# A change to a kernel

A Trainium2 kernel in Tile. Each change is traced through the code before it is run; then its result is given, and at the end why.

## The inputs

From the reference program:

~~~python
D_MODEL = 2048
BATCH = 1
SEQ = 512
DEPTH = 1
HEAD_DIM = 128
D_ATTN = D_MODEL // 2
N_ATTN_HEADS = D_ATTN // HEAD_DIM
D_GMLP = D_MODEL - D_ATTN
N_GMLP_HEADS = D_GMLP // HEAD_DIM
D_MIX = D_ATTN + D_GMLP
CHUNK = 128
Q_BLOCK = 128
D_FF = 4 * D_MODEL
D_IN_PROJ = 3 * D_ATTN + N_ATTN_HEADS + 2 * D_GMLP
EPS = 1e-6
kernel_name = "hymba_fox_gmlp_hybrid_block"
_first_inputs = setup_inputs
_narrow_inputs = setup_inputs
~~~

The reference program's inputs, by name, type and shape:

~~~text
x: float32 [1, 512, 2048]
norm_mix_g: float32 [1, 2048]
w_in: float32 [1, 2048, 5128]
b_f: float32 [1, 8]
gmlp_ln_g: float32 [1, 1024]
gmlp_ln_b: float32 [1, 1024]
w_s: float32 [1, 8, 128, 128]
b_s: float32 [1, 8, 128]
attn_out_g: float32 [1, 1024]
gmlp_out_g: float32 [1, 1024]
w_out: float32 [1, 2048, 2048]
norm_ffn_g: float32 [1, 2048]
w_ff1: float32 [1, 2048, 8192]
w_ff2: float32 [1, 8192, 2048]
norm_final_g: float32 [2048]
~~~

## The kernel

This version passes the check below.

~~~python
import math
import concourse.bass as bass
from concourse import mybir
from concourse.masks import make_identity
from concourse._compat import with_exitstack
F32 = mybir.dt.float32
F32R = mybir.dt.float32r
BF16 = mybir.dt.bfloat16
AF = mybir.ActivationFunctionType
ALU = mybir.AluOpType
AX = mybir.AxisListType
PE = mybir.EngineType.PE
P = 128
D = 2048
S = 512
NT = S // P
KT = D // P
DA = 1024
H = 8
DFF = 8192
NU = DFF // 512
EPS = 1e-6
GELU_C = math.sqrt(2.0 / math.pi)
GELU_B = 0.044715
MASKED = -1.0e30
G_MIX, G_OUT, G_FFN, B_S, B_F = 0, 16, 32, 48, 56
AHEAD = 3
@with_exitstack
def hybrid_block(ctx, tc, xT, win, wf_in, wout, w1, w2, cols_in, ln_in, ws_in, gf_in, out):
    nc = tc.nc
    const = ctx.enter_context(tc.tile_pool(name="const", bufs=1))
    xs_pool = ctx.enter_context(tc.tile_pool(name="xs_pool", bufs=32))
    raw_pool = ctx.enter_context(tc.tile_pool(name="raw_pool", bufs=4))
    w_pool = ctx.enter_context(tc.tile_pool(name="w_pool", bufs=4))
    s8_pool = ctx.enter_context(tc.tile_pool(name="s8_pool", bufs=10))
    t2_pool = ctx.enter_context(tc.tile_pool(name="t2_pool", bufs=8))
    sm = ctx.enter_context(tc.tile_pool(name="sm", bufs=4))
    ps_mm = ctx.enter_context(tc.tile_pool(name="ps_mm", bufs=6, space=bass.MemoryType.PSUM))
    ps_ax = ctx.enter_context(tc.tile_pool(name="ps_ax", bufs=1, space=bass.MemoryType.PSUM))
    ctx.enter_context(tc.manual_schedule(engines={PE}))
    def s8(name, dtype=F32):
        return s8_pool.tile([P, 4, 512], dtype, tag="s8", name=name)
    def t2(name, dtype=F32):
        return t2_pool.tile([P, 512], dtype, tag="t2", name=name)
    def mm(name):
        return ps_mm.tile([P, 512], F32, tag="mm", name=name)
    def ax(name, which=0):
        return ps_ax.tile([P, 512], F32, tag=f"ax{which}", name=name)
    def f(ap):
        return ap.bitcast(F32)
    warm = t2("warm").bitcast(BF16)[:, 0:512]
    nc.vector.memset(warm, 0.0)
    nc.scalar.copy(sm.tile([P, 1], F32, tag="r", name="act_warm"), warm[:, 0:1])
    ident = const.tile([P, P], F32, name="ident")
    make_identity(nc, ident)
    ident_r = const.tile([P, P], F32R, name="ident_r")
    nc.vector.tensor_copy(ident_r, ident)
    ones_r = const.tile([P, P], F32R, name="ones_r")
    nc.gpsimd.memset(f(ones_r), 1.0)
    neg_half = const.tile([P, 1], F32, name="neg_half")
    nc.gpsimd.memset(neg_half, -0.5)
    one_col = const.tile([P, 1], F32, name="one_col")
    nc.gpsimd.memset(one_col, 1.0)
    mask = const.tile([P, P], F32, name="mask")
    nc.gpsimd.memset(mask, 0.0)
    nc.gpsimd.affine_select(out=mask, in_=mask, pattern=[[-1, P]], compare_op=ALU.is_ge,
                            fill=MASKED, base=0, channel_multiplier=1)
    cols = const.tile([P, 57], F32, name="cols")
    pwarm = ax("pwarm")
    for _ in range(12):
        nc.tensor.matmul(pwarm, lhsT=warm[:, 0:P], rhs=warm, start=True, stop=True)
    xh = [xs_pool.tile([P, 512], F32R, tag="xs", name=f"xh{k}") for k in range(KT)]
    xl = [xs_pool.tile([P, 512], F32R, tag="xs", name=f"xl{k}") for k in range(KT)]
    ss1 = const.tile([P, 512], F32, tag="ssum", name="ss1")
    xr = [s8(f"xr{c}") for c in range(4)]
    nc.scalar.dma_start(out=cols, in_=cols_in)
    def load_x(k, n, eng=None):
        (eng or nc.sync).dma_start(out=xr[k // 4][:, k % 4:k % 4 + n, :], in_=xT[k:k + n].rearrange("k p c -> p k c"))
    def split_x(k):
        t = xr[k // 4][:, k % 4, :]
        nc.scalar.copy(xh[k], t)
        nc.vector.tensor_tensor(xl[k], t, f(xh[k]), ALU.subtract)
    def square_x(k):
        t = xr[k // 4][:, k % 4, :]
        if k == 0:
            nc.scalar.activation(ss1, t, AF.Square)
        else:
            nc.scalar.activation(t, t, AF.Square)
            nc.gpsimd.tensor_tensor(ss1, ss1, t, ALU.add)
    def inv_root(dst, src, n, m, eps=EPS):
        nc.vector.tensor_scalar(dst, src, 1.0 / n, eps, ALU.mult, ALU.add)
        nc.gpsimd.tensor_tensor(dst, dst, neg_half[:, 0:1].broadcast_to([P, m]), ALU.pow)
    def sum_inv_root(r, ss, n, name):
        pr = ax(f"pr_{name}", 1)
        for tb in range(NT):
            nc.tensor.matmul(pr[:, tb:tb + 1], lhsT=ss[:, tb * P:(tb + 1) * P], rhs=one_col,
                             start=True, stop=True)
        inv_root(r, pr[:, 0:NT], n, NT)
    def spread_parts(r, name):
        dg, dh, dl = t2(f"dg_{name}"), t2(f"dh_{name}", F32R), t2(f"dl_{name}", F32R)
        for tb in range(NT):
            nc.vector.tensor_scalar(dg[:, tb * P:(tb + 1) * P], ident, r[:, tb:tb + 1], None, ALU.mult)
        nc.scalar.copy(dh, dg)
        nc.vector.tensor_tensor(dl, dg, f(dh), ALU.subtract)
        return dh, dl
    def spread(dst, dh, dl, name):
        pb = ax(f"pb_{name}", 1)
        nc.tensor.matmul(pb, lhsT=ones_r, rhs=dh, start=True, stop=False)
        nc.tensor.matmul(pb, lhsT=ones_r, rhs=dl, start=False, stop=True)
        nc.vector.tensor_copy(dst, pb)
    def mm3(ps, ah, al, bh, bl, start, stop):
        nc.tensor.matmul(ps, lhsT=ah, rhs=bh, start=start, stop=False)
        nc.tensor.matmul(ps, lhsT=ah, rhs=bl, start=False, stop=False)
        nc.tensor.matmul(ps, lhsT=al, rhs=bh, start=False, stop=stop)
    def split_w(raw, gcol, name, pool, tags):
        wh = pool.tile([P, 512], F32R, tag=tags[0], name=f"wh_{name}")
        wl = pool.tile([P, 512], F32R, tag=tags[1], name=f"wl_{name}")
        if gcol is None:
            nc.scalar.copy(wh, raw)
            nc.vector.tensor_tensor(wl, raw, f(wh), ALU.subtract)
        else:
            g = cols[:, gcol:gcol + 1]
            nc.scalar.activation(wh, raw, AF.Copy, scale=g)
            nc.vector.scalar_tensor_tensor(wl, raw, g, f(wh), ALU.mult, ALU.subtract)
        return wh, wl
    def load_pair(src, name, parts=1):
        raw = raw_pool.tile([P, 2, 512], F32, tag="raw", name=f"raw_{name}")
        flat = raw.rearrange("p a b -> p (a b)")
        for i in range(parts):
            c = slice(i * 1024 // parts, (i + 1) * 1024 // parts)
            nc.sync.dma_start(out=flat[:, c], in_=src[:, c])
        return raw
    units = []
    def unit(name, src, piece, nk, gcol, act, feature_major, done, pre=None, split=None, post=None):
        units.append(dict(name=name, src=src, piece=piece, nk=nk, gcol=gcol, act=act,
                          feature_major=feature_major, done=done, pre=pre, split=split,
                          post=post))
    tasks = []
    def start_task(gen, wait=1):
        tasks.append([wait, gen])
    def tick():
        for t in list(tasks):
            t[0] -= 1
            if t[0] <= 0:
                try:
                    t[0] = next(t[1])
                except StopIteration:
                    tasks.remove(t)
    def run_units():
        steps = [(u, k) for u in units for k in range(u["nk"])]
        ready, raws = {}, {}
        def prepare(i):
            u, k = steps[i]
            if u["pre"]:
                u["pre"](k)
            if k % 2 == 0:
                raws[0] = load_pair(u["src"][u["piece"] + k // 2], f"{u['name']}_{k}", 2 if u["pre"] and i == 0 else 1)
            if u["split"]:
                u["split"](k)
            ready[i] = split_w(raws[0][:, k % 2, :], None if u["gcol"] is None else u["gcol"] + k,
                               f"{u['name']}_{k}", w_pool, ("wh", "wl"))
            if u["post"]:
                u["post"](k)
        n = 0
        for i, (u, k) in enumerate(steps):
            while n < len(steps) and n <= i + AHEAD:
                prepare(n)
                n += 1
            if k == 0:
                u["ps"] = [mm(f"ps_{u['name']}_{m}") for m in range(4)]
            wh, wl = ready.pop(i)
            ah, al = u["act"](k)
            for m in range(4):
                c = slice(m * P, (m + 1) * P)
                first, last = k == 0, k == u["nk"] - 1
                if u["feature_major"]:
                    mm3(u["ps"][m], wh[:, c], wl[:, c], ah, al, first, last)
                else:
                    mm3(u["ps"][m], ah[:, c], al[:, c], wh, wl, first, last)
            if k == u["nk"] - 1:
                u["done"](u["ps"])
            tick()
        units.clear()
    def xact(k):
        return xh[k], xl[k]
    r1 = const.tile([P, NT], F32, name="r1")
    rB = const.tile([P, 512], F32, tag="rB", name="rB")
    def norm1_task():
        sum_inv_root(r1, ss1, D, "mix")
        parts = spread_parts(r1, "mix")
        yield 2
        spread(rB, *parts, "mix")
    v_half = {}
    def v_done(half):
        def done(ps):
            vh, vl = s8(f"vh{half}", F32R), s8(f"vl{half}", F32R)
            for tb in range(NT):
                r = r1[:, tb:tb + 1]
                nc.scalar.activation(vh[:, tb, :], ps[tb], AF.Copy, scale=r)
                nc.vector.scalar_tensor_tensor(vl[:, tb, :], ps[tb], r, f(vh[:, tb, :]), ALU.mult, ALU.subtract)
            v_half[half] = (vh, vl)
            if half == 0:
                gates()
        return done
    nFr = const.tile([P, 512], F32R, tag="nF", name="nFr")
    nFq = const.tile([P, NT, H], F32, name="nFq")
    gate = {}
    def gates_load():
        wf = t2("wf")[:, 0:P].rearrange("p (k c) -> p k c", c=H)
        nc.sync.dma_start(out=wf, in_=wf_in)
        gate["wf"], gate["wf2"] = wf, s8("wf2", F32R)
        nc.gpsimd.memset(gate["wf2"].bitcast(F32), 0.0)
        nc.gpsimd.memset(nFr.bitcast(F32), 0.0)
    def gates_prepare():
        wf_g = t2("wf_g")[:, 0:P].rearrange("p (k c) -> p k c", c=H)
        nc.vector.tensor_tensor(wf_g, gate["wf"], cols[:, 0:KT].unsqueeze(2).broadcast_to([P, KT, H]), ALU.mult)
        wf2_v = gate["wf2"].rearrange("p a b -> p (a b)").rearrange("p (k c) -> p k c", c=P)
        nc.scalar.copy(wf2_v[:, :, 0:H], wf_g)
        nc.vector.tensor_tensor(wf2_v[:, :, 32:32 + H], wf_g, f(wf2_v[:, :, 0:H]), ALU.subtract)
        gate["w"] = wf2_v
    def gates():
        pz = ax("pz")
        for k in range(KT):
            nc.tensor.matmul(pz, lhsT=gate["w"][:, k, :], rhs=xh[k], start=(k == 0), stop=False)
            nc.tensor.matmul(pz, lhsT=gate["w"][:, k, :], rhs=xl[k], start=False, stop=(k == KT - 1))
        start_task(gates_task(pz))
    def gates_task(pz):
        zf = t2("zf")
        nc.vector.tensor_copy(zf, pz)
        dup = t2("dup")[:, 0:P]
        nc.gpsimd.memset(dup, 0.0)
        for a in (0, 32):
            nc.vector.tensor_copy(dup[0:64, a:a + H], ident[0:64, 0:H])
            nc.vector.tensor_tensor(dup[0:64, a:a + H], dup[0:64, a:a + H], ident[0:64, 32:32 + H], ALU.add)
        yield 3
        pz2 = ax("pz2", 1)
        nc.tensor.matmul(pz2, lhsT=dup, rhs=zf, start=True, stop=True)
        z = t2("z")
        nc.vector.tensor_tensor(z, pz2, rB, ALU.mult)
        nc.vector.tensor_scalar(z, z, cols[:, B_F:B_F + 1], None, ALU.add)
        nlf, e = t2("nlf"), t2("e")
        nc.vector.tensor_scalar(nlf, z, 0.0, None, ALU.min)
        nc.vector.scalar_tensor_tensor(e, nlf, 2.0, z, ALU.mult, ALU.subtract)
        nc.scalar.activation(e, e, AF.Exp)
        nc.scalar.activation(e, e, AF.Ln, bias=one_col)
        nc.vector.tensor_tensor(nlf, e, nlf, ALU.subtract)
        nF, zero = t2("nF"), t2("zero")
        nc.gpsimd.memset(zero, 0.0)
        nc.vector.tensor_tensor_scan(nF, nlf, zero, 0.0, ALU.add, ALU.add)
        nFh = t2("nFh", F32R)
        nc.scalar.copy(nFh[0:64], nF[0:64])
        nc.scalar.copy(nFr[0:H], nF[0:H])
        nc.vector.tensor_tensor(nFr[32:32 + H], nF[32:32 + H], f(nFh[32:32 + H]), ALU.subtract)
        yield 4
        pF = ax("pF", 1)
        for tb in range(NT):
            nc.tensor.transpose(pF[:, tb * P:(tb + 1) * P], nF[:, tb * P:(tb + 1) * P], ident)
        nc.vector.tensor_copy(nFq, pF.rearrange("p (t c) -> p t c", t=NT)[:, :, 0:H])
    qk = {}
    attnT = {}
    rA = const.tile([P, 512], F32, tag="nF", name="rA")
    attn_h, attn_l = [None] * 2, [None] * 2
    def qk_done(u):
        def done(ps):
            qkh, qkl = s8(f"qkh{u}", F32R), s8(f"qkl{u}", F32R)
            for m in range(4):
                t = t2(f"qkt{u}_{m}")
                nc.vector.scalar_tensor_tensor(t, ps[m], 1.0 / math.sqrt(128.0) if m < 2 else 1.0, rB,
                                               ALU.mult, ALU.mult)
                nc.scalar.copy(qkh[:, m, :], t)
                nc.vector.tensor_tensor(qkl[:, m, :], t, f(qkh[:, m, :]), ALU.subtract)
            qk[u] = (qkh, qkl)
            heads.append(2 * u)
            heads.append(2 * u + 1)
        return done
    heads = []
    def attention_task():
        for h in range(H):
            while not heads:
                yield 1
            heads.pop(0)
            start_task(head_task(h), 2)
            yield 8
    def head_task(h):
        i = h % 2
        hc = slice((h % 4) * P, (h % 4 + 1) * P)
        qkh, qkl = qk[h // 2]
        sel = sm.tile([P, P], F32R, tag="sel", name=f"sel{h}", bufs=2)
        nc.vector.tensor_tensor(sel, ident[:, h:h + 1].broadcast_to([P, P]),
                                ident[:, 32 + h:33 + h].broadcast_to([P, P]), ALU.add)
        pB = ax(f"pB{h}", 1)
        nc.tensor.matmul(pB, lhsT=sel, rhs=nFr, start=True, stop=True)
        nFk, nFm = t2(f"nFk{h}"), t2(f"nFm{h}")
        nc.scalar.copy(nFk, pB)
        nc.vector.tensor_tensor(nFm.rearrange("p (t c) -> p t c", c=P), pB.rearrange("p (t c) -> p t c", c=P),
                                mask.unsqueeze(1).broadcast_to([P, NT, P]), ALU.add)
        p = {}
        def scores(qb):
            n = (qb + 1) * P
            q = slice(qb * P, n)
            pS = ax(f"pS{h}_{qb}")
            mm3(pS[:, 0:n], qkh[:, i, q], qkl[:, i, q], qkh[:, 2 + i, 0:n], qkl[:, 2 + i, 0:n], True, True)
            p[qb] = t2(f"p{h}_{qb}")
            mx = sm.tile([P, 2], F32, tag="mx", name=f"mx{h}_{qb}")
            m = mx[:, 0:1]
            if qb:
                nc.vector.tensor_tensor_reduce(p[qb][:, 0:qb * P], pS[:, 0:qb * P], nFk[:, 0:qb * P], 1.0, -3.0e38,
                                               ALU.add, ALU.max, accum_out=m)
            nc.vector.tensor_tensor_reduce(p[qb][:, q], pS[:, q], nFm[:, q], 1.0, m if qb else -3.0e38,
                                           ALU.add, ALU.max, accum_out=mx[:, 1:2])
            nFc = nFq[:, qb, h:h + 1]
            nc.vector.tensor_scalar(m, mx[:, 1:2], nFc, None, ALU.subtract)
            nc.vector.tensor_scalar(m, m, -1.0, nFc, ALU.mult, ALU.subtract)
            rs = sm.tile([P, 1], F32, tag="rs", name=f"rs{h}_{qb}")
            nc.scalar.activation(p[qb][:, 0:n], p[qb][:, 0:n], AF.Exp, bias=m, accum_out=rs)
            nc.vector.reciprocal(rs, rs)
            nc.vector.tensor_scalar(p[qb][:, 0:n], p[qb][:, 0:n], rs, None, ALU.mult)
        def transposes(qb):
            q = slice(qb * P, (qb + 1) * P)
            pT = ax(f"pT{h}_{qb}", 1)
            for kb in range(qb + 1):
                nc.tensor.transpose(pT[:, kb * P:(kb + 1) * P], p[qb][:, kb * P:(kb + 1) * P], ident)
            pTv = pT.rearrange("p (k c) -> p k c", c=P)[:, 0:qb + 1, :]
            nc.scalar.copy(pth[:, 0:qb + 1, q], pTv)
            nc.vector.tensor_tensor(ptl[:, 0:qb + 1, q], pTv, f(pth[:, 0:qb + 1, q]), ALU.subtract)
        scores(0)
        yield 1
        scores(1)
        yield 1
        scores(2)
        yield 1
        pth, ptl = s8(f"pth{h}", F32R), s8(f"ptl{h}", F32R)
        transposes(0)
        scores(3)
        yield 1
        transposes(1)
        yield 1
        transposes(2)
        yield 1
        transposes(3)
        yield 3
        vh, vl = v_half[h // 4]
        pO = ax(f"pO{h}", 1)
        for kb in range(NT):
            c = slice(kb * P, S)
            mm3(pO[:, c], vh[:, kb, hc], vl[:, kb, hc], pth[:, kb, c], ptl[:, kb, c], kb == 0, kb == NT - 1)
        if h % 4 == 0:
            attnT[h // 4] = s8(f"attnT{h // 4}")
        a = attnT[h // 4][:, h % 4, :]
        nc.scalar.copy(a, pO)
        if h == 0:
            attnT["ss"] = const.tile([P, 512], F32, tag="ssum", name="ssa")
            nc.gpsimd.tensor_tensor(attnT["ss"], a, a, ALU.mult)
        else:
            sq = t2(f"sqa{h}")
            nc.gpsimd.tensor_tensor(sq, a, a, ALU.mult)
            nc.gpsimd.tensor_tensor(attnT["ss"], attnT["ss"], sq, ALU.add)
        if h == H - 1:
            yield 3
            r = sm.tile([P, NT], F32, tag="rt", name="rt_attn")
            sum_inv_root(r, attnT["ss"], DA, "attn")
            parts = spread_parts(r, "attn")
            yield 5
            spread(rA, *parts, "attn")
    def attn_split_task():
        for c in range(2):
            attn_h[c], attn_l[c] = s8(f"ah{c}", F32R), s8(f"al{c}", F32R)
            for j in range(4):
                nc.scalar.copy(attn_h[c][:, j, :], attnT[c][:, j, :])
                nc.vector.tensor_tensor(attn_l[c][:, j, :], attnT[c][:, j, :], f(attn_h[c][:, j, :]), ALU.subtract)
                yield 1
    def gelu_take(ps, dst):
        for tb in range(NT):
            nc.scalar.activation(dst[:, tb, :], ps[tb], AF.Copy, scale=r1[:, tb:tb + 1])
    def gelu_twice(z, name):
        w = t2(f"w{name}")
        nc.scalar.activation(w, z, AF.Square)
        nc.vector.scalar_tensor_tensor(w, w, 1.0 / GELU_B, z, ALU.add, ALU.mult)
        nc.scalar.activation(w, w, AF.Tanh, scale=GELU_C * GELU_B)
        nc.vector.scalar_tensor_tensor(z, w, 1.0, z, ALU.add, ALU.mult)
    gv, gvh, gvl = {}, {}, {}
    bn = const.tile([P, NT, 2, 6], F32, name="bn")
    mv = const.tile([P, NT, 2], F32, name="mv")
    rstd = const.tile([P, NT], F32, name="rstd")
    gate_w = {}
    def spatial_weight(h):
        ws = sm.tile([P, P], F32, tag="sel", name=f"ws{h}", bufs=2)
        wsh = sm.tile([P, P], F32R, tag="wsh", name=f"wsh{h}", bufs=2)
        wsl = sm.tile([P, P], F32R, tag="wsl", name=f"wsl{h}", bufs=2)
        nc.gpsimd.dma_start(out=ws, in_=ws_in[h])
        nc.gpsimd.affine_select(out=ws, in_=ws, pattern=[[1, P]], compare_op=ALU.is_ge,
                                fill=0.0, base=0, channel_multiplier=-1)
        nc.scalar.copy(wsh, ws)
        nc.vector.tensor_tensor(wsl, ws, f(wsh), ALU.subtract)
        gate_w[h] = wsh, wsl
    def zv_done(c):
        def done(ps):
            gv[c] = s8(f"gv{c}")
            gelu_take(ps, gv[c])
            start_task(zv_task(c))
        return done
    def zv_task(c):
        if c == 0:
            gate_w["ln"] = s8("ln")
            nc.scalar.dma_start(out=gate_w["ln"], in_=ln_in.broadcast_to([P, 4, 512]))
        for tb in range(NT):
            gelu_twice(gv[c][:, tb, :], f"zv{c}_{tb}")
            nc.vector.bn_stats(bn[:, tb, c, :], gv[c][:, tb, :])
            yield 1
        if c == 0:
            return
        ln = gate_w["ln"]
        for tb in range(NT):
            nc.vector.bn_aggr(mv[:, tb, :], bn[:, tb, :, :].rearrange("p a b -> p (a b)"))
        inv_root(rstd.unsqueeze(2), mv[:, :, 1:2], 1.0, NT, 4.0 * EPS)
        yield 1
        for cc in range(2):
            gvh[cc], gvl[cc] = s8(f"gvh{cc}", F32R), s8(f"gvl{cc}", F32R)
            for tb in range(NT):
                g = gv[cc][:, tb, :]
                nc.vector.scalar_tensor_tensor(g, g, mv[:, tb, 0:1], ln[:, cc, :], ALU.subtract, ALU.mult)
                nc.vector.scalar_tensor_tensor(g, g, rstd[:, tb:tb + 1], ln[:, 2 + cc, :], ALU.mult, ALU.add)
                nc.scalar.copy(gvh[cc][:, tb, :], g)
                nc.vector.tensor_tensor(gvl[cc][:, tb, :], g, f(gvh[cc][:, tb, :]), ALU.subtract)
                yield 1
    ssg = const.tile([P, NT, 2], F32, name="ssg")
    rg = const.tile([P, NT], F32, name="rg")
    rG = const.tile([P, 512], F32, tag="rB", name="rG")
    gm_h, gm_l = [None] * 2, [None] * 2
    def zu_done(c):
        def done(ps):
            u = s8(f"u{c}")
            gelu_take(ps, u)
            start_task(mix_task(c, u))
        return done
    def mix_task(c, u):
        def mix(j):
            h = 4 * c + j
            hc = slice(j * P, (j + 1) * P)
            pm = ax(f"pm{h}").rearrange("p (t c) -> p t c", c=P)
            wsh, wsl = gate_w[h]
            mm3(pm, wsh, wsl, gvh[c][:, :, hc], gvl[c][:, :, hc], True, True)
            nc.vector.scalar_tensor_tensor(u[:, :, hc], pm, cols[:, B_S + h:B_S + h + 1], u[:, :, hc],
                                           ALU.add, ALU.mult)
        def turn(j):
            if j == 0:
                gm_h[c], gm_l[c] = s8(f"gh{c}", F32R), s8(f"gl{c}", F32R)
            pg = ax(f"pg{c}_{j}", 1 - j % 2)
            for tb in range(NT):
                nc.tensor.transpose(pg[:, tb * P:(tb + 1) * P], u[:, tb, j * P:(j + 1) * P], ident)
            nc.scalar.copy(gm_h[c][:, j, :], pg)
            nc.vector.tensor_tensor(gm_l[c][:, j, :], pg, f(gm_h[c][:, j, :]), ALU.subtract)
        for tb in range(NT):
            gelu_twice(u[:, tb, :], f"zu{c}_{tb}")
            spatial_weight(4 * c + tb) if tb < 2 else None
            yield 1
        yield 2
        mix(0)
        spatial_weight(4 * c + 2)
        yield 1
        mix(1)
        spatial_weight(4 * c + 3)
        yield 2
        mix(2)
        yield 1
        mix(3)
        turn(0)
        if c == 0:
            start_task(attn_split_task())
        yield 2
        turn(1)
        yield 1
        turn(2)
        for tb in range(NT):
            nc.scalar.activation(t2(f"sqg{c}_{tb}"), u[:, tb, :], AF.Square, accum_out=ssg[:, tb, c:c + 1])
        if c == 1:
            nc.vector.tensor_reduce(rg, ssg, axis=AX.X, op=ALU.add)
            inv_root(rg, rg, DA, NT, 4.0 * EPS)
            parts = spread_parts(rg, "gm")
        yield 1
        turn(3)
        if c == 1:
            yield 4
            spread(rG, *parts, "gm")
    oa = {}
    ffn = {}
    rF = const.tile([P, 512], F32, tag="rB", name="rF")
    def a_done(c):
        def done(ps):
            oa[c] = s8(f"oa{c}")
            for m in range(4):
                o = oa[c][:, m, :]
                nc.vector.tensor_tensor(o, ps[m], rA, ALU.mult)
                nc.gpsimd.tensor_tensor(o, o, f(xh[4 * c + m]), ALU.add)
                nc.gpsimd.tensor_tensor(o, o, f(xl[4 * c + m]), ALU.add)
        return done
    def g_done(c):
        def done(ps):
            for m in range(4):
                k = 4 * c + m
                o = oa[c][:, m, :]
                t = t2(f"x2_{k}")
                nc.vector.tensor_tensor(t, ps[m], rG, ALU.mult)
                nc.vector.tensor_tensor(t, t, o, ALU.add)
                nc.scalar.copy(xh[k], t)
                nc.vector.tensor_tensor(xl[k], t, f(xh[k]), ALU.subtract)
                if k == 0:
                    ffn["ss"] = const.tile([P, 512], F32, tag="ssum", name="ssf")
                    nc.scalar.activation(ffn["ss"], t, AF.Square)
                else:
                    nc.scalar.activation(t, t, AF.Square)
                    nc.gpsimd.tensor_tensor(ffn["ss"], ffn["ss"], t, ALU.add)
            if c == 3:
                start_task(norm2_task(), 6)
                start_task(residual_task(), 2)
        return done
    def norm2_task():
        r = sm.tile([P, NT], F32, tag="rt", name="rt_ffn")
        sum_inv_root(r, ffn["ss"], D, "ffn")
        parts = spread_parts(r, "ffn")
        yield 4
        spread(rF, *parts, "ffn")
    acc = []
    def residual_task():
        for c in range(4):
            acc.append(s8(f"acc{c}"))
            for m in range(4):
                k = 4 * c + m
                px = ax(f"px{k}")
                for tb in range(NT):
                    tcols = slice(tb * P, (tb + 1) * P)
                    nc.tensor.matmul(px[:, tcols], lhsT=xh[k][:, tcols], rhs=ident_r, start=True, stop=False)
                    nc.tensor.matmul(px[:, tcols], lhsT=xl[k][:, tcols], rhs=ident_r, start=False, stop=True)
                nc.scalar.copy(acc[c][:, :, m * P:(m + 1) * P], px.rearrange("p (t c) -> p t c", c=P))
                yield 1
    sq2 = {}
    def f1_done(u):
        def done(ps):
            sh, sl = s8(f"sh{u}", F32R), s8(f"sl{u}", F32R)
            for m in range(4):
                a = t2(f"a{u}_{m}")
                nc.vector.scalar_tensor_tensor(a, ps[m], 0.0, rF, ALU.max, ALU.mult)
                nc.scalar.activation(a, a, AF.Square)
                nc.scalar.copy(sh[:, m, :], a)
                nc.vector.tensor_tensor(sl[:, m, :], a, f(sh[:, m, :]), ALU.subtract)
            sq2[u] = (sh, sl)
        return done
    def f2_done(fb):
        def done(ps):
            for tb in range(NT):
                a = acc[fb][:, tb, :]
                nc.vector.tensor_tensor(a, a, ps[tb], ALU.add)
        return done
    def s_act(u):
        return lambda k: (sq2[u][0][:, k, :], sq2[u][1][:, k, :])
    def last_unit():
        u = NU - 1
        sh, sl = sq2[u]
        gf = s8("gf")
        nc.scalar.dma_start(out=gf, in_=gf_in.broadcast_to([P, 4, 512]))
        for tb in range(NT):
            tcols = slice(tb * P, (tb + 1) * P)
            ps = [mm(f"psl_{tb}_{fb}") for fb in range(4)]
            ss = sm.tile([P, 4], F32, tag="ss", name=f"ss{tb}")
            r = sm.tile([P, 1], F32, tag="r", name=f"r{tb}")
            for fb in range(4):
                a = acc[fb][:, tb, :]
                for k in range(4):
                    wh, wl = last_w[fb, k]
                    mm3(ps[fb], sh[:, k, tcols], sl[:, k, tcols], wh, wl, k == 0, k == 3)
                nc.vector.tensor_tensor(a, a, ps[fb], ALU.add)
                nc.scalar.activation(t2(f"sql{tb}_{fb}"), a, AF.Square, accum_out=ss[:, fb:fb + 1])
                if fb < 3:
                    nc.gpsimd.tensor_tensor(a, a, gf[:, fb, :], ALU.mult)
            nc.vector.tensor_reduce(r, ss, axis=AX.X, op=ALU.add)
            inv_root(r, r, D, 1)
            for fb in (3, 0, 1, 2):
                a = acc[fb][:, tb, :]
                if fb == 3:
                    nc.vector.scalar_tensor_tensor(a, a, r, gf[:, fb, :], ALU.mult, ALU.mult)
                elif fb == 1:
                    nc.vector.tensor_scalar(a, a, r, None, ALU.mult)
                else:
                    nc.scalar.activation(a, a, AF.Copy, scale=r)
                nc.sync.dma_start(out=out[tb * P:(tb + 1) * P, fb * 512:(fb + 1) * 512], in_=a)
    last_w = {}
    def last_weights_task():
        for kp in range(2):
            for fb in range(4):
                raw = load_pair(w2[((NU - 1) * 4 + fb) * 2 + kp], f"last{fb}_{kp}")
                for kk in range(2):
                    last_w[fb, 2 * kp + kk] = split_w(raw[:, kk, :], None, f"last{fb}_{2 * kp + kk}",
                                                      xs_pool, ("xs", "xs"))
                yield 1
    def first_load(k):
        if k == 0:
            load_x(0, 1)
            load_x(1, 1, nc.scalar)
        elif k % 2 == 0:
            load_x(k, 2)
    def first_post(k):
        square_x(k)
        if k == 4:
            gates_load()
        if k == 12:
            gates_prepare()
        if k == KT - 1:
            start_task(norm1_task(), AHEAD)
    def in_unit(i, name, feature_major, done, *hooks):
        unit(name, win, 8 * i, KT, G_MIX, xact, feature_major, done, *hooks)
    in_unit(0, "v0", False, v_done(0), first_load, split_x, first_post)
    in_unit(1, "qk0", True, qk_done(0))
    in_unit(2, "qk1", True, qk_done(1))
    in_unit(3, "v1", False, v_done(1))
    in_unit(4, "qk2", True, qk_done(2))
    in_unit(5, "qk3", True, qk_done(3))
    in_unit(6, "zv0", False, zv_done(0))
    in_unit(7, "zv1", False, zv_done(1))
    in_unit(8, "zu0", False, zu_done(0))
    in_unit(9, "zu1", False, zu_done(1))
    def a_unit(c):
        unit(f"oa{c}", wout, 8 * c, 8, G_OUT,
             lambda k: (attn_h[k // 4][:, k % 4, :], attn_l[k // 4][:, k % 4, :]), True, a_done(c))
    def g_unit(c):
        unit(f"og{c}", wout, 8 * c + 4, 8, G_OUT + 8,
             lambda k: (gm_h[k // 4][:, k % 4, :], gm_l[k // 4][:, k % 4, :]), True, g_done(c))
    a_unit(0)
    a_unit(1)
    g_unit(0)
    g_unit(1)
    a_unit(2)
    g_unit(2)
    a_unit(3)
    g_unit(3)
    def f1_unit(u):
        unit(f"f{u}", w1, 8 * u, KT, G_FFN, xact, True, f1_done(u))
    def f2_unit(u):
        for fb in range(4):
            unit(f"g{u}_{fb}", w2, (4 * u + fb) * 2, 4, None, s_act(u), False, f2_done(fb))
    f1_unit(0)
    for u in range(1, NU):
        f1_unit(u)
        if u < NU - 1:
            f2_unit(u - 1)
    start_task(attention_task())
    run_units()
    start_task(last_weights_task())
    f2_unit(NU - 2)
    run_units()
    last_unit()
def _pieces(np, w):
    k, c = w.shape
    return w.reshape(k // 256, 2, P, c // 512, 512).transpose(3, 0, 2, 1, 4).reshape(-1, P, 1024)
def kernel(**inputs):
    import numpy as _np
    import concourse.bacc as _bacc
    import concourse.tile as _tile
    from concourse import mybir as _mybir
    from concourse.bass_utils import run_bass_kernel_spmd as _run
    a = {k: _np.asarray(v) for k, v in inputs.items()}
    w_in = a["w_in"][0]
    z0 = 3 * DA + H
    order = [w_in[:, 2 * DA:2 * DA + 512]]
    for u in range(4):
        if u == 2:
            order.append(w_in[:, 2 * DA + 512:3 * DA])
        order += [w_in[:, 256 * u:256 * (u + 1)], w_in[:, DA + 256 * u:DA + 256 * (u + 1)]]
    order += [w_in[:, z0 + DA:z0 + 2 * DA], w_in[:, z0:z0 + DA]]
    columns = [a["norm_mix_g"][0], a["attn_out_g"][0], a["gmlp_out_g"][0], a["norm_ffn_g"][0], a["b_s"][0].reshape(-1)]
    forget = _np.zeros((1, P), a["b_f"].dtype)
    forget[0, 0:H] = forget[0, 32:32 + H] = a["b_f"][0]
    laid = {
        "xT": a["x"][0].T.reshape(KT, P, S),
        "win": _pieces(_np, _np.concatenate(order, axis=1)),
        "wf": w_in[:, 3 * DA:z0].reshape(KT, P, H).transpose(1, 0, 2),
        "wout": _pieces(_np, a["w_out"][0]),
        "w1": _pieces(_np, a["w_ff1"][0]),
        "w2": a["w_ff2"][0].reshape(NU, 2, 2, P, 4, 512).transpose(0, 4, 1, 3, 2, 5).reshape(-1, P, 1024),
        "cols": _np.concatenate([_np.concatenate(columns).reshape(56, P), forget]).T,
        "ln": _np.concatenate([a["gmlp_ln_g"][0], a["gmlp_ln_b"][0]]).reshape(1, 4, 512),
        "ws": a["w_s"][0].transpose(0, 2, 1),
        "gf": a["norm_final_g"].reshape(1, 4, 512),
    }
    nc = _bacc.Bacc("TRN2", target_bir_lowering=False, num_devices=1)
    arrays, args = {}, []
    for name, v in laid.items():
        v = _np.ascontiguousarray(v)
        arrays[f"in_{name}_dram"] = v
        args.append(nc.dram_tensor(f"in_{name}_dram", v.shape, _mybir.dt.from_np(v.dtype), kind="ExternalInput").ap())
    args.append(nc.dram_tensor("out_0_dram", (S, D), F32, kind="ExternalOutput").ap())
    with _tile.TileContext(nc) as tc:
        hybrid_block(tc, *args)
    r = _run(nc, [arrays], core_ids=[0])
    return r.results[0]["out_0_dram"].reshape(1, S, D)
~~~

## The check

Each version is built for the chip and then run in the instruction-level simulator with its race detector on. The run must end, and the outputs must be finite and agree with the reference within bounds. A version can fail by a data race, a semaphore race, a deadlock, NaN or inf, wrong values, a read of memory that it has not written, or a refusal by the build. The simulator fills memory that was never written with NaN and refuses most reads of bytes that still belong to an earlier tile. Tile gives a tile its slot at its first write; tiles of one tag take their slots in the order in which the code first writes them, while other ready work may be reordered; a deadlock over slots is found when the kernel is built. The race detector takes semaphore waits and drains, with what follows from them, as order. Queue order serves between TensorE's matmuls and transposes, except in the row-tile case below; on another engine it does not order a compute instruction's write after an earlier compute instruction's read, whatever the distance. It also counts as data races, when nothing orders them, two engines on one PSUM bank and 32-partition quadrant, reads included; two matmuls from different row tiles of one tiling mode into one bank and quadrant; and two Pool instructions in which different Q7 cores both read or both write the same 16 partitions, the cores being counted from each operand's start partition. A wait on an engine's compute instruction covers its earlier compute instructions. Most reads of SBUF or PSUM bytes last written under another tensor's name are refused, padding included.

## Change 1, to the kernel above

~~~diff
--- before.py
+++ after.py
@@ -23,10 +23,10 @@
 GELU_C = math.sqrt(2.0 / math.pi)
 GELU_B = 0.044715
 MASKED = -1.0e30
-G_MIX, G_OUT, G_FFN, B_S, B_F = 0, 16, 32, 48, 56
+G_MIX, G_OUT, G_FFN, B_S, B_F, G_LAST = 0, 16, 32, 48, 56, 57
 AHEAD = 3
 @with_exitstack
-def hybrid_block(ctx, tc, xT, win, wf_in, wout, w1, w2, cols_in, ln_in, ws_in, gf_in, out):
+def hybrid_block(ctx, tc, xT, win, wf_in, wout, w1, w2, cols_in, ln_in, ws_in, out):
     nc = tc.nc
     const = ctx.enter_context(tc.tile_pool(name="const", bufs=1))
     xs_pool = ctx.enter_context(tc.tile_pool(name="xs_pool", bufs=32))
@@ -65,7 +65,7 @@
     nc.gpsimd.memset(mask, 0.0)
     nc.gpsimd.affine_select(out=mask, in_=mask, pattern=[[-1, P]], compare_op=ALU.is_ge,
                             fill=MASKED, base=0, channel_multiplier=1)
-    cols = const.tile([P, 57], F32, name="cols")
+    cols = const.tile([P, 73], F32, name="cols")
     pwarm = ax("pwarm")
     for _ in range(12):
         nc.tensor.matmul(pwarm, lhsT=warm[:, 0:P], rhs=warm, start=True, stop=True)
@@ -485,34 +485,37 @@
     oa = {}
     ffn = {}
     rF = const.tile([P, 512], F32, tag="rB", name="rF")
+    part = {}
     def a_done(c):
         def done(ps):
-            oa[c] = s8(f"oa{c}")
-            for m in range(4):
-                o = oa[c][:, m, :]
-                nc.vector.tensor_tensor(o, ps[m], rA, ALU.mult)
-                nc.gpsimd.tensor_tensor(o, o, f(xh[4 * c + m]), ALU.add)
-                nc.gpsimd.tensor_tensor(o, o, f(xl[4 * c + m]), ALU.add)
-        return done
-    def g_done(c):
-        def done(ps):
+            if c != 2:
+                oa[c] = s8(f"oa{c}")
             for m in range(4):
                 k = 4 * c + m
-                o = oa[c][:, m, :]
-                t = t2(f"x2_{k}")
+                o = part[k] = t2(f"part{k}") if c == 2 else oa[c][:, m, :]
+                nc.vector.tensor_tensor(o, ps[m], rA, ALU.mult)
+                nc.gpsimd.tensor_tensor(o, o, f(xh[k]), ALU.add)
+                nc.gpsimd.tensor_tensor(o, o, f(xl[k]), ALU.add)
+        return done
+    def g_done(c):
+        def done(ps):
+            if c == 2:
+                oa[c] = s8(f"oa{c}")
+            for m in range(4):
+                k = 4 * c + m
+                o, t = oa[c][:, m, :], t2(f"x2_{k}")
                 nc.vector.tensor_tensor(t, ps[m], rG, ALU.mult)
-                nc.vector.tensor_tensor(t, t, o, ALU.add)
-                nc.scalar.copy(xh[k], t)
-                nc.vector.tensor_tensor(xl[k], t, f(xh[k]), ALU.subtract)
+                nc.vector.tensor_tensor(o, part[k], t, ALU.add)
+                nc.scalar.copy(xh[k], o)
+                nc.vector.tensor_tensor(xl[k], o, f(xh[k]), ALU.subtract)
                 if k == 0:
                     ffn["ss"] = const.tile([P, 512], F32, tag="ssum", name="ssf")
-                    nc.scalar.activation(ffn["ss"], t, AF.Square)
+                    nc.scalar.activation(ffn["ss"], o, AF.Square)
                 else:
-                    nc.scalar.activation(t, t, AF.Square)
+                    nc.scalar.activation(t, o, AF.Square)
                     nc.gpsimd.tensor_tensor(ffn["ss"], ffn["ss"], t, ALU.add)
             if c == 3:
                 start_task(norm2_task(), 6)
-                start_task(residual_task(), 2)
         return done
     def norm2_task():
         r = sm.tile([P, NT], F32, tag="rt", name="rt_ffn")
@@ -520,19 +523,6 @@
         parts = spread_parts(r, "ffn")
         yield 4
         spread(rF, *parts, "ffn")
-    acc = []
-    def residual_task():
-        for c in range(4):
-            acc.append(s8(f"acc{c}"))
-            for m in range(4):
-                k = 4 * c + m
-                px = ax(f"px{k}")
-                for tb in range(NT):
-                    tcols = slice(tb * P, (tb + 1) * P)
-                    nc.tensor.matmul(px[:, tcols], lhsT=xh[k][:, tcols], rhs=ident_r, start=True, stop=False)
-                    nc.tensor.matmul(px[:, tcols], lhsT=xl[k][:, tcols], rhs=ident_r, start=False, stop=True)
-                nc.scalar.copy(acc[c][:, :, m * P:(m + 1) * P], px.rearrange("p (t c) -> p t c", c=P))
-                yield 1
     sq2 = {}
     def f1_done(u):
         def done(ps):
@@ -547,42 +537,58 @@
         return done
     def f2_done(fb):
         def done(ps):
-            for tb in range(NT):
-                a = acc[fb][:, tb, :]
-                nc.vector.tensor_tensor(a, a, ps[tb], ALU.add)
+            for m in range(4):
+                a = oa[fb][:, m, :]
+                nc.vector.tensor_tensor(a, a, ps[m], ALU.add)
         return done
     def s_act(u):
         return lambda k: (sq2[u][0][:, k, :], sq2[u][1][:, k, :])
     def last_unit():
-        u = NU - 1
-        sh, sl = sq2[u]
-        gf = s8("gf")
-        nc.scalar.dma_start(out=gf, in_=gf_in.broadcast_to([P, 4, 512]))
-        for tb in range(NT):
-            tcols = slice(tb * P, (tb + 1) * P)
-            ps = [mm(f"psl_{tb}_{fb}") for fb in range(4)]
-            ss = sm.tile([P, 4], F32, tag="ss", name=f"ss{tb}")
-            r = sm.tile([P, 1], F32, tag="r", name=f"r{tb}")
+        sh, sl = sq2[NU - 1]
+        n = S // 2
+        for half in range(2):
+            last = half == 1
+            c = slice(half * n, (half + 1) * n)
+            ss = const.tile([P, 512], F32, tag="ssum", name=f"ssl{half}")[:, 0:n]
             for fb in range(4):
-                a = acc[fb][:, tb, :]
-                for k in range(4):
-                    wh, wl = last_w[fb, k]
-                    mm3(ps[fb], sh[:, k, tcols], sl[:, k, tcols], wh, wl, k == 0, k == 3)
-                nc.vector.tensor_tensor(a, a, ps[fb], ALU.add)
-                nc.scalar.activation(t2(f"sql{tb}_{fb}"), a, AF.Square, accum_out=ss[:, fb:fb + 1])
-                if fb < 3:
-                    nc.gpsimd.tensor_tensor(a, a, gf[:, fb, :], ALU.mult)
-            nc.vector.tensor_reduce(r, ss, axis=AX.X, op=ALU.add)
-            inv_root(r, r, D, 1)
-            for fb in (3, 0, 1, 2):
-                a = acc[fb][:, tb, :]
-                if fb == 3:
-                    nc.vector.scalar_tensor_tensor(a, a, r, gf[:, fb, :], ALU.mult, ALU.mult)
-                elif fb == 1:
-                    nc.vector.tensor_scalar(a, a, r, None, ALU.mult)
+                for m in range(4):
+                    a, mc = oa[fb][:, m, c], slice(m * P, (m + 1) * P)
+                    ps = mm(f"psl_{half}_{fb}_{m}")[:, 0:n]
+                    for k in range(4):
+                        wh, wl = last_w[fb, k]
+                        mm3(ps, wh[:, mc], wl[:, mc], sh[:, k, c], sl[:, k, c], k == 0, k == 3)
+                    nc.vector.tensor_tensor(a, a, ps, ALU.add)
+                    if fb == 0 and m == 0:
+                        nc.scalar.activation(ss, a, AF.Square)
+                    else:
+                        sq = t2(f"sql{half}_{fb}_{m}")[:, 0:n]
+                        nc.scalar.activation(sq, a, AF.Square)
+                        nc.vector.tensor_tensor(ss, ss, sq, ALU.add)
+                    g = cols[:, G_LAST + 4 * fb + m:G_LAST + 4 * fb + m + 1]
+                    nc.scalar.activation(a, a, AF.Copy, scale=g)
+            last_norm(half, ss, c, n)
+    def last_norm(half, ss, c, n):
+        pr = ax(f"pr_last{half}", 0)
+        for j in range(n // P):
+            nc.tensor.matmul(pr[:, j:j + 1], lhsT=ss[:, j * P:(j + 1) * P], rhs=one_col, start=True, stop=True)
+        r = sm.tile([P, NT], F32, tag="rt", name=f"rt_last{half}")[:, 0:n // P]
+        inv_root(r, pr[:, 0:n // P], D, n // P)
+        dg = t2(f"dg_last{half}")[:, 0:n]
+        for j in range(n // P):
+            nc.vector.tensor_scalar(dg[:, j * P:(j + 1) * P], ident, r[:, j:j + 1], None, ALU.mult)
+        pb = ax(f"pb_last{half}", 1)[:, 0:n]
+        nc.tensor.matmul(pb, lhsT=f(ones_r), rhs=dg, start=True, stop=True)
+        rT = t2(f"rT{half}")[:, 0:n]
+        nc.scalar.copy(rT, pb)
+        for fb in range(4):
+            for m in range(4):
+                a = oa[fb][:, m, c]
+                if m == 3:
+                    nc.gpsimd.tensor_tensor(a, a, rT, ALU.mult)
                 else:
-                    nc.scalar.activation(a, a, AF.Copy, scale=r)
-                nc.sync.dma_start(out=out[tb * P:(tb + 1) * P, fb * 512:(fb + 1) * 512], in_=a)
+                    nc.vector.tensor_tensor(a, a, rT, ALU.mult)
+            nc.sync.dma_start(out=out[fb * 512:(fb + 1) * 512, c].rearrange("(m p) c -> p m c", p=P),
+                              in_=oa[fb][:, :, c])
     last_w = {}
     def last_weights_task():
         for kp in range(2):
@@ -629,14 +635,14 @@
     g_unit(0)
     g_unit(1)
     a_unit(2)
+    a_unit(3)
     g_unit(2)
-    a_unit(3)
     g_unit(3)
     def f1_unit(u):
         unit(f"f{u}", w1, 8 * u, KT, G_FFN, xact, True, f1_done(u))
     def f2_unit(u):
         for fb in range(4):
-            unit(f"g{u}_{fb}", w2, (4 * u + fb) * 2, 4, None, s_act(u), False, f2_done(fb))
+            unit(f"g{u}_{fb}", w2, (4 * u + fb) * 2, 4, None, s_act(u), True, f2_done(fb))
     f1_unit(0)
     for u in range(1, NU):
         f1_unit(u)
@@ -676,10 +682,9 @@
         "wout": _pieces(_np, a["w_out"][0]),
         "w1": _pieces(_np, a["w_ff1"][0]),
         "w2": a["w_ff2"][0].reshape(NU, 2, 2, P, 4, 512).transpose(0, 4, 1, 3, 2, 5).reshape(-1, P, 1024),
-        "cols": _np.concatenate([_np.concatenate(columns).reshape(56, P), forget]).T,
+        "cols": _np.concatenate([_np.concatenate(columns).reshape(56, P), forget, a["norm_final_g"].reshape(KT, P)]).T,
         "ln": _np.concatenate([a["gmlp_ln_g"][0], a["gmlp_ln_b"][0]]).reshape(1, 4, 512),
         "ws": a["w_s"][0].transpose(0, 2, 1),
-        "gf": a["norm_final_g"].reshape(1, 4, 512),
     }
     nc = _bacc.Bacc("TRN2", target_bir_lowering=False, num_devices=1)
     arrays, args = {}, []
@@ -687,8 +692,8 @@
         v = _np.ascontiguousarray(v)
         arrays[f"in_{name}_dram"] = v
         args.append(nc.dram_tensor(f"in_{name}_dram", v.shape, _mybir.dt.from_np(v.dtype), kind="ExternalInput").ap())
-    args.append(nc.dram_tensor("out_0_dram", (S, D), F32, kind="ExternalOutput").ap())
+    args.append(nc.dram_tensor("out_0_dram", (D, S), F32, kind="ExternalOutput").ap())
     with _tile.TileContext(nc) as tc:
         hybrid_block(tc, *args)
     r = _run(nc, [arrays], core_ids=[0])
-    return r.results[0]["out_0_dram"].reshape(1, S, D)
+    return _np.ascontiguousarray(r.results[0]["out_0_dram"].T).reshape(1, S, D)
~~~

### Trace

1. The hunks, in order.
 - Constants and signature: `G_LAST = 57` is added and `gf_in` leaves the argument list.
 - `cols` goes from 57 to 73 columns.
 - `a_done`/`g_done`: `part` is new. For c == 2 the partial lives in four `t2` tiles, and `oa[2]` (tag s8) is made in `g_done(2)`. `oa` now keeps x2. `start_task(residual_task(), 2)` goes.
 - `residual_task` and `acc` are removed, with the `px` tiles on ax0.
 - `f2_done` adds into `oa[fb][:, m, :]`.
 - `last_unit` works on two token halves, feature-major, using ssum, mm, t2 and `cols`. `last_norm` uses ax0, ax1, tag rt and t2, and stores by DMA to a [D, S] output.
 - Unit order becomes a2, a3, g2, g3. `f2_unit` is feature-major.
 - Host: `cols` gains 16 rows, `gf` goes, and the output is transposed.

2. Arguments and columns. `laid` without `gf` gives xT, win, wf, wout, w1, w2, cols, ln, ws, then out: ten, in the signature's order. Host rows are 16+8+8+16+8 = 56, then `forget` at row 56, then the final gain at 57..72. `G_LAST + 4 * fb + m` peaks at 57+15 = 72, the last of 73 columns. Row 57+j holds features 128j..128j+127, matching `oa[fb][:, m]` with j = 4fb+m. The one `cols` DMA writes every column.

3. Space is close, so bytes per partition:
 - s8 81920, xs 65536, raw 16384, w 16384, t2 16384: 196608.
 - sm: sel, wsh and wsl are 3072; the small tags r, mx, rs, rt are a few hundred with padding.
 - const: ident, ident_r, ones_r, mask 2048; ssum, rB, nF 6144; cols 292; small ones about 440 before padding.
 - Total is about 209 KB against about 212,800 bytes.
 The change adds 64 bytes to cols and removes the `ss` tag's four buffers from sm. At 16 data bytes each those are at least 64 bytes, so the sum does not grow. It fits.

4. s8 slots (10) through the output projection. At `a_done(1)` the live tiles are ah0, al0, ah1, al1, gh0, gl0, gh1, gl1, oa0, oa1: exactly 10. That needs u1 gone. With `zu1` done at tick 0, `mix_task(1)` runs gelu at 0..3, mix(0) at 6, mix(1) at 7, mix(2) at 9, mix(3) and turn(0) at 10, turn(1) at 12, turn(2) at 13, turn(3) at 14. The `a_done(1)` comes at step 16, so u1's last PE read precedes it in the manual order.
 Formerly oa0 was freed by `g_done(0)`; now oa0 and oa1 stay. Does `a_done(2)` need an eleventh slot? No: `if c != 2` skips it and the partials go to t2. `a_done(3)` writes oa3 only after unit oa3's matmuls, the last readers of ah/al, so four slots become free. Live then are four gm tiles, oa0, oa1, oa3: 7. `g_done(2)` adds oa2: 8. The order of first writes, oa3 then oa2, matches the code. No cycle.

5. t2 slots (8) with four partials held. Part8..11 are written in `a_done(2)` at about step 40 after `zu1`. Attention and the mix tasks have ended by tick 18 (14+4), so no task wants t2 there. `a_done(3)` takes none. In `g_done(2)`, x2_8..x2_11 fill the other four, and `nc.vector.tensor_tensor(o, part[k], t, ALU.add)` ends each partial's life. Each t is released after the Pool add. Neither wait depends on a later tile. Closed.

6. Does `g_done` overwrite an input that is still wanted? It writes `xh[k]`, `xl[k]` for its own c. `a_done(c)` reads the same k and precedes it for every c: a2, a3, g2, g3. In `g_done(0)`, `part[k]` and `o` are the same slice of oa0, an elementwise in-place add as the old `o` adds were. For c == 3 likewise. The sum of squares now reads o = x2, the same value as the old t. rA and rG are ready well before: the rG spread is at tick 18 and `g_done(0)` at 24.

7. Removed residual task. Its `acc` was a token-major copy of xh+xl; oa now holds x2 itself in feature-major form. Nothing else reads `acc`. `ident_r` is left written and unread, which harms nothing: `act_warm` is in the same position. The norm2 spread happens at about 6+4 ticks, before `f1_done(0)` at 16.

8. FFN accumulation. With `feature_major` True, `mm3(u["ps"][m], wh[:, c], wl[:, c], ah, al, ...)` has lhsT = w2 block [128 hidden, 128 features] and rhs = `sq2[u][0][:, k, :]` [128 hidden, 512 tokens]. The output is [features, tokens], one 2 KiB bank. `f2_done` adds ps[m] into feature block 4fb+m. For u=0, fb=0, k=3: piece 0+1, second half, hidden 384..511, matching sq2 block 3. s8 holds four oa and two sq2 pairs: 8.

9. `last_unit`, first trip: half 0, n 256, c = 0:256. `ps` is an mm bank cut to 256 columns. `last_w[fb, k]` exists for 16 keys, made by a task of 8 turns during 16 steps; 32 xs tiles fit the 32 slots as xh/xl are dead by then. k==0 starts, k==3 stops, each group in its own bank: no shared clearing. 32 groups rotate over 6 buffers, each freed by the Vector add.
 The order is add, Square into `ss` or `sq`, then `activation(a, a, AF.Copy, scale=g)`. Does the gain reach the statistic? No: the Square precedes it in program order, and the write after that read is a dependency that Tile tracks. Likewise `last_norm` multiplies after the gain. `g` is [P, 1] F32, a legal ScalarE scale.

10. The `ss` tile has tag ssum with one buffer. ssf's last read is norm2's matmul, long past. ssl1's first write needs ssl0's release, at the two pr matmuls of `last_norm(0)`, which are before half 1's matmuls in PE order. Those pr matmuls wait only for Vector and Scalar work on half 0. No cycle. Only 0:n is written and only 0:n read.

11. `last_norm`. pr columns 0 and 1 are single fp32 matmuls with start True, and `inv_root(r, pr[:, 0:2], D, 2)` reads just those two. VectorE reads PSUM; the `pow` on Pool has SBUF r and neg_half, so Pool avoids PSUM as the Trainium skill's PSUM page requires. `dg` is fully written by j = 0, 1. `lhsT=f(ones_r)` with F32 dg is an all-F32 pair; the product is sum over p of 1·dg[p, t] = r[t] on every partition. `rT` is copied to SBUF by ScalarE, so the Pool multiply at m == 3 has only SBUF operands. ax0 and ax1 are separate banks, and each former tile is released earlier.

12. The store. The DRAM side [512, 256] rearranged gives [128, 4, 256], row m·128+p; the SBUF side `oa[fb][:, :, c]` has partition in dim 0, then 4 and 256, innermost contiguous. The shapes agree and the steps stay inside the tile row. The waits on Pool's and Vector's writes are Tile's. Half 1 touches columns 256:512, disjoint from what half 0 stores. In all, 4 × 2 stores cover [2048, 512], and the host transposes to [S, D].

13. Weighing. The tightest new place is slot pressure from keeping oa0 and oa1: it closes on `if c != 2` and on a3 moved ahead of g2. The riskiest access is the in-place gain on `oa` after its Square, closed by program order under tracked dependencies. Layout, gain index and hidden-block index all agree. The forecast is a pass, with leftover doubt on the builder's slot handling and space padding.

Verdict before the run: it passes the check (chance of passing: 90 in 100).

### Result

The version passed the check.

## Why change 1 passed

A near version deadlocked:

~~~text
DeadlockException: Deadlock detected!
Tile oa2_5203 (needed by I-5204, InstTensorTensor from kernel.py::493) is waiting for a slot of tag 's8' of pool 's8_pool' (bufs=10); all of that tag's slots are held by ah0_4159, ah1_4266, al0_4160, al1_4267, gh0_4134, gh1_4558, gl0_4135, gl1_4559, oa0_4497, oa1_4710.
Tile wh_og2_4_5238 (needed by I-5240, InstActivation from kernel.py::123) is waiting for a slot of tag 'wh' of pool 'w_pool' (bufs=4); all of that tag's slots are held by wh_og2_0_5153, wh_og2_1_5169, wh_og2_2_5187, wh_og2_3_5216.
[cut]
~~~

From that version to this one:

~~~diff
--- before.py
+++ after.py
@@ -486,20 +486,25 @@
     ffn = {}
     rF = const.tile([P, 512], F32, tag="rB", name="rF")
+    part = {}
     def a_done(c):
         def done(ps):
-            oa[c] = s8(f"oa{c}")
+            if c != 2:
+                oa[c] = s8(f"oa{c}")
             for m in range(4):
-                o = oa[c][:, m, :]
+                k = 4 * c + m
+                o = part[k] = t2(f"part{k}") if c == 2 else oa[c][:, m, :]
                 nc.vector.tensor_tensor(o, ps[m], rA, ALU.mult)
-                nc.gpsimd.tensor_tensor(o, o, f(xh[4 * c + m]), ALU.add)
-                nc.gpsimd.tensor_tensor(o, o, f(xl[4 * c + m]), ALU.add)
+                nc.gpsimd.tensor_tensor(o, o, f(xh[k]), ALU.add)
+                nc.gpsimd.tensor_tensor(o, o, f(xl[k]), ALU.add)
         return done
     def g_done(c):
         def done(ps):
+            if c == 2:
+                oa[c] = s8(f"oa{c}")
             for m in range(4):
                 k = 4 * c + m
                 o, t = oa[c][:, m, :], t2(f"x2_{k}")
                 nc.vector.tensor_tensor(t, ps[m], rG, ALU.mult)
-                nc.vector.tensor_tensor(o, o, t, ALU.add)
+                nc.vector.tensor_tensor(o, part[k], t, ALU.add)
                 nc.scalar.copy(xh[k], o)
                 nc.vector.tensor_tensor(xl[k], o, f(xh[k]), ALU.subtract)
@@ -631,6 +636,6 @@
     g_unit(1)
     a_unit(2)
+    a_unit(3)
     g_unit(2)
-    a_unit(3)
     g_unit(3)
     def f1_unit(u):
~~~

The tightest place is tag `s8` with 10 slots. Because `oa` now keeps x2 to the end, `oa0` and `oa1` stay held. When unit a2 ends, ah0, ah1, al0, al1, gh0, gh1, gl0, gl1, oa0 and oa1 fill every slot, exactly the ten that the message lists.

The near version wrote `oa2` in `a_done(2)` and ran g2 before a3. The missing slot could come only from `ah`/`al`, which a3 still reads, or from `gh`/`gl`, which g2 and g3 still read. Unit a2's four PSUM tiles stay held until `a_done(2)` reads them, and 6 `mm` buffers leave only two for g2's four. TensorE, scheduled in written order, therefore stops in g2. The `wh_og2_4` line agrees, with wh_og2_0 to wh_og2_3 held.

Two edits break the cycle. `t2(f"part{k}") if c == 2` drains a2's PSUM into four of the eight `t2` slots. `a_unit(3)` ahead of `g_unit(2)` then ends the `ah`/`al` reads, so oa3 and later oa2 find slots, 8 in use. By the code the move of a3 needs the `t2` partials, since with a2's PSUM still held a3 itself would get only two `mm` buffers (not run). Whether the partials alone would do is not shown: the `x2_` multiplies do not need `oa2`, so they could empty g2's PSUM and let a3 run.

The deciding rule, that a slot is taken at first write and returned only after the last access, comes from the stated check and the message.

On a chip. No chip run of this version is shown, and a pass in the simulator leaves that open.

The trace in hindsight. Step 4 decided it: it counted the ten live tiles at `a_done(1)`, saw that `if c != 2` avoids an eleventh, and that a3 before g2 frees four. Step 5 closed the `t2` side: four partials plus four x2 tiles make 8. Neither names the 6 `mm` buffers, which is why a2's partials must leave PSUM before a3 can run. The pass settles the doubt over slot handling and space padding left in step 13.

To carry over. When a change makes tiles of a tag live longer, count that tag's holders at each later first write, and check that the work that would free a slot comes earlier in TensorE's written order and can get its PSUM buffers.
